# A change to a kernel

A Trainium2 kernel in raw Bass. Each change is traced through the code before it is run; then its result is given, and at the end why.

## The inputs

From the reference program:

~~~python
D_MODEL = 1024
BATCH = 1
SEQ = 256
DEPTH = 2
D_CONV_A = 512
CONV_A_WIDTH = 3
D_CONV_B = 512
CONV_B_WIDTH = 31
N_HEADS = 16
HEAD_DIM = 64
D_ATTN = N_HEADS * HEAD_DIM
BLOCK_Q = 128
N_GROUPS = 4
EXPERTS_PER_GROUP = 8
N_EXPERTS = N_GROUPS * EXPERTS_PER_GROUP
TOP_K = 2
D_EXPERT = 512
ROW_CHUNK = 256
LN_EPS = 1e-5
DEEPNORM_ALPHA = (2 * DEPTH) ** 0.25
DEEPNORM_BETA = (8 * DEPTH) ** -0.25
N_EVEN = (DEPTH + 1) // 2
N_ODD = DEPTH // 2
D_IN_EVEN = 3 * D_CONV_A + 2 * D_CONV_B
D_MIX_EVEN = D_CONV_A + D_CONV_B
RMS_EPS = 1e-6
ROPE_THETA = 500000.0
SSD_HEAD_DIM = 64
SSD_D_INNER = D_MODEL
SSD_HEADS = SSD_D_INNER // SSD_HEAD_DIM
SSD_GROUPS = 4
SSD_D_STATE = 128
SSD_CONV = 4
SSD_CHUNK = 256
SSD_CONV_DIM = SSD_D_INNER + 2 * SSD_GROUPS * SSD_D_STATE
DIL_PAIRS = ((128, 1), (512, 4), (2048, 16))
DIL_HEAD_DIM = 64
DIL_HEADS_PER_GROUP = 8
DIL_HEADS = DIL_HEADS_PER_GROUP * len(DIL_PAIRS)
DIL_QKV = DIL_HEADS * DIL_HEAD_DIM
MOBA_HEAD_DIM = 64
def setup_inputs(seed=0):
    out = dict(first_inputs(seed))
    for name, value in second_inputs(seed + 1).items():
        if name != "x":
            out[name + "_2"] = value
    return out
def setup_inputs(seed=0):
    import zlib
    import numpy as np
    out = dict(_drawn_inputs(seed))
    spreads = {}
    factors = {'even_conv_b_bias': 3.97,
     'even_norm_b_b': 7.411,
     'router_group_b': 8.0,
     'router_expert_b': 6.291,
     'even_conv_b_2': 6.188,
     'even_q_norm_2': 8.0,
     'even_k_norm_2': 8.0,
     'odd_norm_w_2': 5.751,
     'odd_q_norm_2': 8.0,
     'odd_k_norm_2': 8.0}
    for name, (base, spread) in spreads.items():
        noise = np.random.default_rng([zlib.crc32(name.encode()), seed]).standard_normal(out[name].shape)
        drawn = base * np.exp(spread * noise) if base else spread * noise
        out[name] = jnp.asarray(drawn.astype(out[name].dtype))
    for name, factor in factors.items():
        out[name] = (out[name] * factor).astype(out[name].dtype)
    return out
~~~

## The kernel

This version passes the check below. Parts that the changes do not touch are left out, as marked.

~~~python
from contextlib import ExitStack
import numpy as np
import concourse.bass as bass
from concourse import mybir
F32 = mybir.dt.float32
I32 = mybir.dt.int32
ALU = mybir.AluOpType
ACT = mybir.ActivationFunctionType
AX = mybir.AxisListType.X
P = 128
TOK = 256
D = 1024
KT = D // P
ALPHA = 4 ** 0.25
# ... lines 15 to 24 stand in the diff
HEAD_COLS = 384
# ... lines 26 to 32 stand in the diff
TURN = {name: n for n, name in enumerate(TURNS)}
def layout(items):
    at, out = 0, {}
    for name, n in items:
# ... lines 37 to 39 left out
CONST, CONST_WORDS = layout([
    ("ident", P), ("alpha", P), ("upto", P), ("ones", P), ("before", P), ("from_on", P),
    ("mean", P), ("iota", SLOTS), ("rev8", 8), ("rev4", 4), ("stick_mul", HEAD_COLS),
    ("stick_add", HEAD_COLS), ("ssd_add", HEAD_COLS), ("att_add", 4 * HEAD_COLS),
    ("cos", 16), ("sin", 16)])
PARAM, PARAM_WORDS = layout([
    ("conv_a", 4 * CONV_A), ("conv_b", 4 * CONV_B), ("conv_bb", 4), ("norm_g", 4), ("norm_b", 4),
    ("router_w", 2 * KT * 36), ("router_b", 72), ("dt_w", KT * 16), ("conv2_w", 64),
    ("conv2_b", 16), ("norm4", 8), ("norm5", 8), ("ssd_norm", 8), ("dt_b", 16), ("a_log", 16),
    ("d_skip", 16), ("qk4", 128), ("qk5", 128)])
def constants():
# ... lines 51 to 57 left out
    put("ident", row == col)
# ... lines 59 to 64 left out
    put("iota", np.broadcast_to(np.arange(SLOTS), (P, SLOTS)))
    put("rev8", np.broadcast_to(8 - np.arange(8), (P, 8)))
    put("rev4", np.broadcast_to(4 - np.arange(4), (P, 4)))
# ... lines 68 to 88 left out
def build(nc, a, out, first=0, last=5):
    on = range(first, last + 1)
# ... lines 91 to 98 left out
    with ctx:
# ... lines 100 to 102 left out
        def sem(name):
            if name not in sems:
                sems[name] = ctx.enter_context(nc.semaphore(name))
            return sems[name]
        ring = sb("ring", RING * SLOT_WORDS)
# ... lines 108 to 110 left out
        xT_w = sb("xT", KT * TOK)
        ln_w = sb("ln_rows", 2 * D)
        arena = sb("arena", ARENA)
        ps = ctx.enter_context(nc.psum_tensor("ps", [P, 8, 512], F32))
        def bank(b):
            return ps[:, b, :]
        def C(name):
            return con[:, CONST[name][0]:CONST[name][1]]
        def Q(name):
            return par[:, PARAM[name][0]:PARAM[name][1]]
        class Region:
            def __init__(self, at=0, whole=None, size=ARENA):
                self.at, self.whole, self.size = at, arena if whole is None else whole, size
            def __call__(self, words, pattern=None, **dims):
# ... lines 125 to 127 left out
                return v.rearrange(pattern, **dims) if pattern else v
        ident, ones = C("ident"), C("ones")
        x = x_w[:, :].rearrange("p (t c) -> p t c", t=2)
        xT = xT_w[:, :].rearrange("p (k t) -> p k t", k=KT)
        lnr = ln_w[:, :].rearrange("p (r c) -> p r c", r=2)
        slot8 = [ring[:, s * SLOT_WORDS:(s + 1) * SLOT_WORDS].rearrange("p (k n) -> p k n", k=8)
                 for s in range(RING)]
        slot4 = [ring[:, s * SLOT_WORDS:(s + 1) * SLOT_WORDS].rearrange("p (k n) -> p k n", k=4)
                 for s in range(RING)]
        sm = Region(whole=sb("small", 640), size=640)
        stats = sm(24, "p (t n s) -> p t n s", t=2, n=2)
        mv = sm(4, "p (t s) -> p t s", t=2)
        rstd = sm(2, "p (t s) -> p t s", t=2)
        lg = sm(72, "p (t n) -> p t n", t=2)
        gm = sm(2, "p (t n) -> p t n", t=2)
        ge = sm(8, "p (t n) -> p t n", t=2)
        gate = sm(2, "p (t n) -> p t n", t=2)
        g1h = sm(8, "p (t n) -> p t n", t=2)
        tie4 = sm(8, "p (t n) -> p t n", t=2)
        picked = sm(64, "p (t g j) -> p t g j", t=2, g=4)
        el = sm(16, "p (t n) -> p t n", t=2)
        tie8 = sm(16, "p (t n) -> p t n", t=2)
        top = sm(4, "p (n t o) -> p n t o", n=2, t=2)
        one_hot = sm(32, "p (n t j) -> p n t j", n=2, t=2)
        dexp = sm(2, "p (t n) -> p t n", t=2)
        w12 = sm(4, "p (n t o) -> p n t o", n=2, t=2)
        s8 = sm(16, "p (t n) -> p t n", t=2)
# ... lines 155 to 161 stand in the diff
        cnt_i = sb("cnt_i", 1, I32)
        root_w = sb("root_w", 3 * TOK)
        x_in = sem("x_in")
        const_in = sem("const_in")
        ln_in = sem("ln_in")
        w_in = [sem(f"w_in{s}") for s in range(RING)]
        chunk_done = sem("chunk_done")
# ... lines 169 to 172 left out
        def arrive(eng, g):
            eng.wait_ge(w_in[g % RING], 16 * (g // RING + 1))
        def wait_x(eng, stage):
            if stage == first:
                eng.wait_ge(x_in, 16)
            else:
                eng.wait_ge(x_ready, stage - first)
        class Steps:
            def __init__(self, eng, name):
                self.eng, self.sem, self.n = eng, sem(name), 0
# ... lines 183 to 185 left out
            def settle(self):
                if self.n:
                    self.eng.wait_ge(self.sem, self.n)
            def settle_but(self, n):
                self.eng.wait_ge(self.sem, self.n - n)
# ... lines 191 to 194 left out
        cv_mixT = r(KT * TOK, "p (k t) -> p k t", k=KT)
# ... lines 196 to 198 left out
        cv_sq = r(4 * TOK, "p (m t) -> p m t", m=4)
        cv_a = r(3 * 4 * TOK, "p (c m t) -> p c m t", c=3, m=4)
        cv_apad = r(4 * (TOK + CONV_A - 1), "p (m t) -> p m t", m=4)
# ... lines 202 to 213 stand in the diff
        sk_qk = r(2 * KT * TOK, "p (k t) -> p k t", k=2 * KT)
        sk_v = r(2 * D, "p (t c) -> p t c", t=2)
        sk_az = r(2 * HEAD_COLS, "p (b c) -> p b c", b=2)
# ... lines 217 to 243 left out
        at_qkT = r(KT * TOK, "p (k t) -> p k t", k=KT)
# ... lines 245 to 253 left out
        def stat(n0, n, **dims):
            return at_stat[:, n0:n0 + n].rearrange(
                "p (g t h) -> p g t h" if "g" in dims else "p (t h) -> p t h", **dims)
# ... lines 257 to 271 left out
        up_v = a["expert_w_up"].rearrange("l e (k p) n -> l e p k n", p=P)
        down_v = a["expert_w_down"].rearrange("l e (k p) n -> l e p k n", p=P)
# ... lines 274 to 294 left out
        def _(sp):
            sp.dma_start(x, a["x"][0].rearrange("(t p) c -> p t c", p=P)).then_inc(x_in, 16)
            def load(g, wide, src):
                if g >= RING:
# ... lines 299 to 334 stand in the diff
                else:
                    for n, (wide, src) in enumerate(streamed(stage)):
                        load(base[stage] + n, wide, src)
            sp.wait_ge(x_ready, len(on))
            sp.dma_start(out_v, x).then_inc(sem("out_stored"), 16)
            sp.wait_ge(sem("out_stored"), 16)
        @block.gpsimd
        def _(pool):
            pool.wait_ge(const_in, 32)
            for n, stage in enumerate(on):
                if stage <= MOE1:
# ... lines 346 to 348 left out
                    for k, v in enumerate((a[f"ln_{kind}_g"], a[f"ln_{kind}_b"])):
                        pool.dma_start(lnr[:, k, :], v[stage // 2:stage // 2 + 1, :]
                                       .broadcast_to([P, D])).then_inc(ln_in, 16)
                if stage == STICK:
                    for h in range(SB_HEADS):
# ... lines 354 to 356 left out
                        pool.tensor_tensor(sk_spm[:, h % 2, :], sk_sp[:, h % 2, :],
                                           C("stick_mul"), ALU.mult).then_inc(sem("sk_spm"), 1)
        @block.tensor
        def _(pe):
            def transposes(name, src):
                for b in range(4):
                    t, kk = b // 2, b % 2
                    for j in range(4):
                        k = 4 * kk + j
                        ins = pe.transpose(bank(b)[:, j * P:(j + 1) * P],
                                           src[:, t, k * P:(k + 1) * P], ident)
# ... lines 368 to 370 left out
            def channels(g, b0):
                arrive(pe, g)
                w = slot8[g % RING]
                for m in range(4):
                    o = ps[:, b0 + m // 2, (m % 2) * TOK:(m % 2 + 1) * TOK]
                    for k in range(KT):
                        ins = pe.matmul(o, w[:, k, m * P:(m + 1) * P], xT[:, k, :],
                                        start=(k == 0), stop=(k == KT - 1))
                ins.then_inc(chunk_done, 1)
            def tokens(g, b0):
# ... lines 381 to 386 left out
                ins.then_inc(chunk_done, 1)
# ... lines 388 to 392 left out
            def output(g0, n_chunks, mixT, scale):
                residual(scale)
                for c in range(n_chunks):
                    arrive(pe, g0 + c)
                    w = slot4[(g0 + c) % RING]
                    for t in range(2):
                        for n in range(2):
                            for k in range(4):
                                ins = pe.matmul(
                                    bank(2 * t + n), mixT[:, 4 * c + k, t * P:(t + 1) * P],
                                    w[:, k, n * 512:(n + 1) * 512], start=False,
                                    stop=(c == n_chunks - 1 and k == 3), skip_group_check=True)
                    ins.then_inc(chunk_done, 1)
            def conv_mixers():
# ... lines 407 to 419 left out
                for m in range(4):
                    ins = pe.matmul(ps[:, 0, 0:TOK], C("mean"), cv_g[:, m, :],
# ... lines 422 to 424 left out
                for m in range(4):
                    ins = pe.matmul(ps[:, 1, 0:TOK], C("mean"), cv_sq[:, m, :],
# ... lines 427 to 430 left out
                output(g + 5, 2, cv_mixT, C("alpha"))
            def moe_round(tag, rnd, first_g, chunk, arrived):
                def s(name):
                    return sem(f"{tag}_{name}")
                def gather(half):
                    for k in range(4):
                        for t in range(2):
                            kk = 4 * half + k
                            ins = pe.matmul(ps[:, 6 + half, k * P:(k + 1) * P],
                                            x[:, t, kk * P:(kk + 1) * P],
# ... lines 441 to 486 stand in the diff
                                            yg[:, n * 512:(n + 1) * 512], start=False,
                                            stop=False, skip_group_check=True)
                    ins.then_inc(s("scattered"), 1)
            def experts(stage, layer):
# ... lines 491 to 493 left out
                rw = Q("router_w").rearrange("p (l k n) -> p l k n", l=2, k=KT)
                for t in range(2):
                    for k in range(KT):
                        ins = pe.matmul(ps[:, 4, t * 36:(t + 1) * 36], xT[:, k, t * P:(t + 1) * P],
                                        rw[:, layer, k, :], start=(k == 0), stop=(k == KT - 1))
                ins.then_inc(sem("logits"), 1)
                residual(C("alpha"))
                pe.wait_ge(sem("chosen"), layer_no(stage))
                pe.matmul(ps[:, 5, 0:32], C("before"), s32[:, 0, :], start=True, stop=True)
                pe.matmul(ps[:, 5, 32:64], ones, s32[:, 0, :], start=True, stop=False)
                pe.matmul(ps[:, 5, 32:64], C("before"), s32[:, 1, :], start=False, stop=True)
                pe.matmul(ps[:, 5, 64:96], ones, s32[:, 0, :], start=True, stop=False)
                pe.matmul(ps[:, 5, 64:96], ones, s32[:, 1, :], start=False, stop=True)\
                    .then_inc(sem("ranked"), 1)
                b0 = base[stage]
                def arrived(eng, i, j):
                    g = b0 + j
                    eng.wait_ge(w_in[g % RING], i * 16 + 16 * (g // RING + 1))
                moe_round(f"m{layer}", 0, b0, chunk_done, arrived)
# ... lines 513 to 524 stand in the diff
                transposes("x2", x)
                wait_T("x2")
                for c in range(4):
                    if c >= 2:
# ... lines 529 to 534 left out
                def z(h):
# ... lines 536 to 539 left out
                    k = sk_qk[p0:p0 + 64, KT + h // 2, :]
# ... lines 541 to 543 left out
                def later(h):
                    pe.wait_ge(sem("sk_spm"), h + 1)
                    b, m = 2 + h % 2, sk_spm[:, h % 2, :]
                    pe.matmul(ps[:, b, 0:TOK], C("from_on"), m[:, 0:TOK], start=True, stop=False,
                              skip_group_check=True)
                    pe.matmul(ps[:, b, P:TOK], ones, m[:, TOK:HEAD_COLS], start=False, stop=True,
                              skip_group_check=True)
                    pe.matmul(ps[:, b, TOK:HEAD_COLS], C("from_on"), m[:, TOK:HEAD_COLS],
                              start=True, stop=True).then_inc(sem("sk_later"), 1)
                def mix(h):
# ... lines 554 to 557 left out
                    pe.matmul(ps[p0:p0 + 64, b, 0:TOK], sk_v[:, 0, h * 64:(h + 1) * 64],
                              w[:, 0:TOK], start=True, stop=False, skip_group_check=True)
                    pe.matmul(ps[p0:p0 + 64, b, P:TOK], sk_v[:, 1, h * 64:(h + 1) * 64],
                              w[:, TOK:HEAD_COLS], start=False, stop=True,
                              skip_group_check=True).then_inc(sem("sk_o"), 1)
# ... lines 563 to 569 left out
                pe.wait_ge(sem("sk_oT"), KT)
# ... lines 571 to 626 left out
            def ssd_dilated():
# ... lines 628 to 669 left out
                def run_sum(h):
# ... lines 671 to 673 left out
                    pe.matmul(o, av[:, 0, h:h + 1].broadcast_to([P, P]),
                              con[:, CONST["upto"][0]:CONST["ones"][1]], start=True, stop=False,
                              skip_group_check=True)
                    pe.matmul(ps[:, 4 + h % 2, P:TOK], av[:, 1, h:h + 1].broadcast_to([P, P]),
                              C("upto"), start=False, stop=True,
                              skip_group_check=True).then_inc(sem("ss_sum"), 1)
# ... lines 680 to 707 left out
            def block_attention():
# ... lines 709 to 726 left out
                output(g + 8, 2, mixT12, ident)
# ... lines 728 to 733 left out
        def _(act):
            step = Steps(act, "act_step")
            roots = [0]
            def move_T(name, dst, scale=1.0):
                for b in (0, 2):
                    act.wait_ge(transposed, 4 * turn[name] + b + 1)
                    act.activation(dst[:, 0:4, (b // 2) * P:(b // 2 + 1) * P],
                                   bank(b).rearrange("p (k c) -> p k c", k=4), ACT.Copy,
                                   scale=scale).then_inc(moved_T, 1)
            def done(g):
                act.wait_ge(chunk_done, g + 1)
# ... lines 745 to 752 left out
            def conv_mixers():
# ... lines 754 to 758 left out
                for c in range(3):
                    done(g + 2 + c)
                    act.activation(cv_a[:, c].rearrange("p (b m) t -> p b (m t)", b=2),
                                   two_banks(4 + 2 * (c % 2)), ACT.Copy)\
# ... lines 763 to 765 left out
                for m in range(4):
                    act.activation(cv_mixT[:, 4 + m, :], cv_g[:, m, :], ACT.Silu,
                                   bias=Q("norm_b")[:, m:m + 1], scale=Q("norm_g")[:, m:m + 1])\
                        .then_inc(sem("cv_mixed"), 1)
                root(2)
# ... lines 771 to 792 stand in the diff
                act.activation(ge, ge_m, ACT.Exp).then_inc(sem("g_exp"), 1)
                act.wait_ge(sem("gap"), layer_no(stage))
                act.activation(dexp[:, :, 0], gap, ACT.Exp).then_inc(sem("d_exp"), 1)
                moe_round(f"m{layer}", 0, chunk_done, base[stage])
# ... lines 797 to 805 stand in the diff
                move_T("x2", xT)
                for c in range(4):
                    done(g + c)
                    act.activation(sk_qk[:, 4 * c:4 * c + 4].rearrange("p (b m) t -> p b (m t)", b=2),
                                   two_banks(4 + 2 * (c % 2)), ACT.Copy,
                                   scale=0.125 if c < 2 else 1.0).then_inc(sem("sk_qk"), 1)
                for c in range(2):
                    done(g + 4 + c)
                    act.activation(sk_v[:, :, c * 512:(c + 1) * 512], two_banks(4 + 2 * c),
                                   ACT.Copy).then_inc(sem("sk_v"), 1)
# ... lines 816 to 831 left out
                def move_o(pr):
                    act.wait_ge(sem("sk_o"), 2 * pr + 2)
                    act.activation(sk_mixT[:, pr, :], ps[:, 4 + pr % 2, 0:TOK], ACT.Copy)\
# ... lines 835 to 843 left out
            def attention(grp, g, lse):
                def squares(n, b):
                    act.wait_ge(chunk_done, n + 1)
# ... lines 847 to 851 left out
                act.wait_ge(chunk_done, g + 2)
                act.activation(at_v, two_banks(2), ACT.Copy).then_inc(sem("at_v"), 1)
# ... lines 854 to 888 left out
            def ssd_dilated():
# ... lines 890 to 897 left out
                for c in range(4):
                    done(g + c)
                    for m in range(4):
                        src = ps[:, 4 + 2 * (c % 2) + m // 2, (m % 2) * TOK:(m % 2 + 1) * TOK]
# ... lines 902 to 908 left out
                for m in range(16):
                    act.wait_ge(sem("ss_conv"), m + 1)
                    act.activation(xa[:, m, :], xa[:, m, :], ACT.Silu).then_inc(sem("ss_silu"), 1)
                for c in range(2):
                    done(g + 4 + c)
                    act.activation(ss_z[:, :, c * 512:(c + 1) * 512], two_banks(4 + 2 * c),
                                   ACT.Silu).then_inc(sem("ss_z"), 1)
# ... lines 916 to 938 left out
            def block_attention():
# ... lines 940 to 943 left out
                for c in range(2):
                    done(g + 6 + c)
                    act.activation(at_g5[:, :, c * 512:(c + 1) * 512], two_banks(4 - 2 * c),
                                   ACT.Silu).then_inc(sem("at_g"), 1)
# ... lines 948 to 955 left out
        def _(dve):
# ... lines 957 to 973 left out
            def inv_root(o, i, scale, eps):
                n = int(np.prod(o.shape[1:]))
                dims = {2: "p (a) -> p a", 3: "p (a b) -> p a b"}[len(o.shape)]
# ... lines 977 to 1004 left out
            def taps(src, dst, w, n, bias=None):
                for k in range(n):
                    for m in range(4):
# ... lines 1008 to 1016 left out
                        else:
                            ins = dve.tensor_scalar(dst[:, m, :], src[:, m, 0:TOK],
                                                    w[:, m * n:m * n + 1], None, mul)
                        step.add(ins)
            def conv_mixers():
# ... lines 1022 to 1025 left out
                dve.wait_ge(chunk_done, g + 2)
# ... lines 1027 to 1035 left out
                dve.sem_inc(sem("cv_convolved"), 1)
# ... lines 1037 to 1043 left out
                step.run(dve.tensor_tensor(
                    cv_g, cv_g, ps[:, 0:1, 0:TOK].broadcast_to([P, 4, TOK]), sub))
# ... lines 1046 to 1048 left out
                dve.tensor_tensor(cv_g, cv_g, cv_rstd.unsqueeze(1).broadcast_to([P, 4, TOK]), mul)\
                    .then_inc(sem("cv_normed"), 1)
                dve.wait_ge(chunk_done, g + 7)
                layer_norm(CONV)
            def first_max(values, n, rev, vmax, one):
                tie = (tie4 if n == 4 else tie8)
                rv = rev.unsqueeze(1).broadcast_to([P, 2, n])
                step.run(dve.tensor_reduce(vmax, values, AX, ALU.max))
                step.run(dve.tensor_tensor(tie, values, vmax.unsqueeze(2).broadcast_to([P, 2, n]),
                                           eq))
                step.run(dve.tensor_tensor(tie, tie, rv, mul))
                step.run(dve.tensor_reduce(gidx, tie, AX, ALU.max))
                step.run(dve.tensor_tensor(one, rv, gidx.unsqueeze(2).broadcast_to([P, 2, n]), eq))
# ... lines 1062 to 1095 stand in the diff
                dve.wait_ge(sem("logits"), no)
                rb = Q("router_b")[:, 36 * layer:36 * layer + 36]
                step.run(dve.tensor_tensor(lg, ps[:, 4, 0:72].rearrange("p (t n) -> p t n", t=2),
                                           rb.unsqueeze(1).broadcast_to([P, 2, 36]), add))
                gmax = gm[:, :, 0]
                first_max(lg[:, :, 0:4], 4, C("rev4"), gmax, g1h)
                dve.tensor_tensor(ge_m, lg[:, :, 0:4], gm.broadcast_to([P, 2, 4]), sub)\
                    .then_inc(sem("shifted"), 1)
                step.run(dve.tensor_tensor(
                    picked, lg[:, :, 4:36].rearrange("p t (g j) -> p t g j", g=4),
                    g1h.unsqueeze(3).broadcast_to([P, 2, 4, 8]), mul))
                step.run(dve.tensor_reduce(el, picked.rearrange("p t g j -> p t j g"), AX, add))
                first_max(el, 8, C("rev8"), top[:, 0, :, 0], one_hot[:, 0])
                step.run(dve.scalar_tensor_tensor(el, one_hot[:, 0], -3e38, el, mul, add))
                first_max(el, 8, C("rev8"), top[:, 1, :, 0], one_hot[:, 1])
# ... lines 1111 to 1113 left out
                four = [P, 2, 4, 8]
                def spread(o, i):
                    return dve.tensor_tensor(o.rearrange("p t (g j) -> p t g j", g=4),
                                             g1h.unsqueeze(3).broadcast_to(four),
                                             i.unsqueeze(2).broadcast_to(four), mul)
# ... lines 1119 to 1127 left out
                step.run(dve.tensor_tensor(w8, one_hot[:, 0], w12[:, 0].broadcast_to([P, 2, 8]),
                                           mul))
                step.run(dve.tensor_tensor(tie8, one_hot[:, 1], w12[:, 1].broadcast_to([P, 2, 8]),
                                           mul))
                step.run(dve.tensor_tensor(w8, w8, tie8, add))
                step.run(spread(wt32, w8))
                step.run(dve.memset(rankm, -1.0))
                dve.wait_ge(sem("ranked"), no)
                step.run(dve.scalar_tensor_tensor(
                    rankm[:, :, 0:32], ps[:, 5, 0:64].rearrange("p (t n) -> p t n", t=2), 1.0,
                    s32, add, mul))
                step.run(dve.tensor_scalar(rankm[:, :, 0:32], rankm[:, :, 0:32], -1.0, None, add))
                step.run(dve.tensor_reduce(cnt_f, ps[:, 5, 64:96], AX, ALU.max))
                dve.tensor_copy(cnt_i[:, :], cnt_f).then_inc(sem(f"m{layer}_counted"), 1)
                moe_round(f"m{layer}", 0, chunk_done, base[stage])
# ... lines 1143 to 1157 stand in the diff
                move_T("x2", xT)
                def soft(h):
                    dve.wait_ge(sem("sk_l"), h + 1)
# ... lines 1161 to 1165 left out
                def logs(h):
# ... lines 1167 to 1172 left out
                    dve.scalar_tensor_tensor(sk_arg[:, h % 2, :], sk_d[:, h % 2, :], 0.0,
                                             C("stick_add"), ALU.min, add)\
# ... lines 1175 to 1180 left out
                dve.wait_ge(chunk_done, g + 8)
                layer_norm(STICK)
            def rms_norm(no):
                dve.wait_ge(sem("h_sq"), 2 * no)
                inv_root(rstd[:, :, 0], mv[:, :, 0], 1.0 / D, RMS_EPS)
                dve.tensor_tensor(at_h, x, rstd.broadcast_to([P, 2, D]), mul)\
                    .then_inc(sem("h_ready"), 1)
            def attention(grp, out_g, gains, mask, lse):
# ... lines 1189 to 1193 left out
                for w, b in ((0, 4), (1, 6)):
                    v = at_qk[:, :, 512 * w:512 * w + 512].rearrange("p t (h d) -> p t h d", d=64)
                    step.run(dve.tensor_tensor(
                        v, two_banks(b).rearrange("p t (h d) -> p t h d", d=64),
                        at_ss[:, :, 8 * w:8 * w + 8].unsqueeze(3).broadcast_to(heads), mul))
                    gain = gains[:, 64 * w:64 * w + 64].unsqueeze(1).unsqueeze(1)
                    step.run(dve.tensor_tensor(v, v, gain.broadcast_to(heads), mul))
# ... lines 1201 to 1210 left out
                dve.sem_inc(sem("at_qk"), 1)
# ... lines 1212 to 1250 left out
            def ssd_dilated():
# ... lines 1252 to 1284 left out
                for u in range(4):
                    dve.wait_ge(sem("ss_turned"), u + 1)
                    dve.tensor_copy(ss_x[:, u // 2, (u % 2) * 512:(u % 2 + 1) * 512],
                                    bank(2 + u % 2)).then_inc(sem("ss_x"), 1)
# ... lines 1289 to 1300 left out
                dve.sem_inc(sem("ss_xdt"), 1)
# ... lines 1302 to 1366 left out
            def finish(chunks):
                dve.wait_ge(chunk_done, chunks)
                dve.tensor_copy(x.rearrange("p t (n c) -> p (t n) c", n=2), ps[:, 0:4, :])\
                    .then_inc(x_ready, 1)
            def block_attention():
# ... lines 1372 to 1384 left out
                dve.sem_inc(sem("at_gated"), 1)
# ... lines 1386 to 1445 left out
~~~

## The check

Each version is built for the chip and then run in the instruction-level simulator with its race detector on. The run must end, and the outputs must be finite and agree with the reference within bounds. A version can fail by a data race, a semaphore race, a deadlock, NaN or inf, wrong values, a read of memory that it has not written, or a refusal by the build. The simulator fills memory that was never written with NaN and refuses most reads of bytes that still belong to an earlier tile.

## Change 1, to the kernel above

~~~diff
--- before.py
+++ after.py
@@ -15,10 +15,12 @@
 LN_EPS, RMS_EPS = 1e-5, 1e-6
 NEG = -1e30
 EXPERTS, GROUPS, PER_GROUP = 32, 4, 8
-PAIRS = EXPERTS // 2
-SLOTS = 64
+QUAD = 4
+QUADS = EXPERTS // QUAD
+SLOTS = P // QUAD
 ROUNDS = TOK // SLOTS
 FFN = 512
+QUAD_CHUNKS = 3 * QUAD
 SB_HEADS = 16
 SSD_HEADS = 16
 CONV_A, CONV_B = 3, 31
@@ -26,7 +28,7 @@
 RING = 6
 SLOT_WORDS = 4096
 ARENA = 15800
-STAGE_CHUNKS = [7, 6 * PAIRS, 8, 6 * PAIRS, 19, 10]
+STAGE_CHUNKS = [7, QUAD_CHUNKS * QUADS, 8, QUAD_CHUNKS * QUADS, 19, 10]
 BASE = [sum(STAGE_CHUNKS[:n]) for n in range(len(STAGE_CHUNKS))]
 CONV, MOE0, STICK, MOE1, SSD, MOBA = range(6)
 TURNS = ["x0", "x1", "x2", "x3", "h4", "y4", "qk0", "qk1", "qk2", "h5", "qk3", "qk4"]
@@ -155,7 +157,7 @@
         w8 = sm(16, "p (t n) -> p t n", t=2)
         s32 = sm(64, "p (t n) -> p t n", t=2)
         wt32 = sm(64, "p (t n) -> p t n", t=2)
-        rankm = sm(68, "p (t n) -> p t n", t=2)
+        rankm = sm(72, "p (t n) -> p t n", t=2)
         cnt_f = sm(1)
         ge_m = sm(8, "p (t n) -> p t n", t=2)
         gap, gidx = sm(2), sm(2)
@@ -202,12 +204,13 @@
         cv_y = r(4 * TOK, "p (m t) -> p m t", m=4)
         cv_rstd = r(TOK)
         r = Region()
-        pick = r(2 * 2 * SLOTS, "p (t e s) -> p t e s", t=2, e=2)
-        pick_w = r(2 * 2 * SLOTS, "p (t e s) -> p t e s", t=2, e=2)
+        pick = r(2 * P, "p (t e s) -> p t e s", t=2, e=QUAD)
+        pick_w = r(2 * P, "p (t e s) -> p t e s", t=2, e=QUAD)
         back = r(TOK)
         xg = r(KT * P, "p (k s) -> p k s", k=KT)
-        sg = r(2 * 4 * SLOTS, "p (e c) -> p e c", e=2)
-        hid = r(4 * P, "p (k s) -> p k s", k=4)
+        sg = r(2 * P, "p (b c) -> p b c", b=2)
+        hid = r(2 * P, "p (b c) -> p b c", b=2)
+        hidT = r(QUAD * P, "p (e c) -> p e c", e=QUAD)
         yg = r(D)
         r = Region()
         sk_mixT = r(KT * TOK, "p (k t) -> p k t", k=KT)
@@ -299,36 +302,36 @@
                     sp.wait_ge(chunk_done, g - RING + 1)
                 dst = (slot8 if wide == 8 else slot4)[g % RING]
                 sp.dma_start(dst, src).then_inc(w_in[g % RING], 16)
-            def expert_chunk(layer, pair, j):
-                if j < 4:
-                    return 8, up_v[layer, 2 * pair + j // 2, :, :, (j % 2) * FFN:(j % 2 + 1) * FFN]
-                return 4, down_v[layer, 2 * pair + j - 4]
+            def expert_chunk(layer, quad, j):
+                if j < 2 * QUAD:
+                    return up_v[layer, quad * QUAD + j // 2, :, 4 * (j % 2):4 * (j % 2) + 4, :]
+                return down_v[layer, quad * QUAD + (j - 2 * QUAD)]
             def experts(stage, layer):
                 b0 = base[stage]
-                for j in range(6):
-                    load(b0 + j, *expert_chunk(layer, 0, j))
-                with sp.Fori(1, PAIRS) as i:
-                    for j in range(6):
+                for j in range(QUAD_CHUNKS):
+                    load(b0 + j, 4, expert_chunk(layer, 0, j))
+                with sp.Fori(1, QUADS) as i:
+                    for j in range(QUAD_CHUNKS):
                         g = b0 + j
-                        sp.wait_ge(chunk_done, i * 6 + (g - RING + 1))
-                        wide, src = expert_chunk(layer, i, j)
-                        sp.dma_start((slot8 if wide == 8 else slot4)[g % RING], src)\
+                        sp.wait_ge(chunk_done, i * QUAD_CHUNKS + (g - RING + 1))
+                        sp.dma_start(slot4[g % RING], expert_chunk(layer, i, j))\
                             .then_inc(w_in[g % RING], 16)
                 sp.wait_ge(sem(f"m{layer}_counted"), 1)
                 n = sp.value_load(cnt_i[0:1, :], min_val=0, max_val=TOK)
+                more_chunk = sem(f"m{layer}_more_chunk")
                 with sp.If(n > SLOTS):
-                    sp.wait_ge(chunk_done, b0 + 6 * PAIRS)
-                    def pair(i):
-                        for j in range(6):
-                            wide, src = expert_chunk(layer, i, j)
-                            sp.dma_start((slot8 if wide == 8 else slot4)[(b0 + j) % RING], src)\
-                                .then_inc(sem(f"m{layer}_more_in"), 16)
-                    pair(0)
-                    for rnd in range(ROUNDS - 1):
-                        with sp.Fori(0 if rnd else 1, PAIRS) as i:
-                            sp.wait_ge(sem(f"m{layer}_more_scattered"), i + rnd * PAIRS)
-                            pair(i)
-                    sp.wait_ge(sem(f"m{layer}_more_scattered"), (ROUNDS - 1) * PAIRS)
+                    sp.wait_ge(chunk_done, b0 + QUAD_CHUNKS * QUADS)
+                    with sp.Fori(0, ROUNDS - 1) as rnd:
+                        with sp.If(n - rnd * SLOTS > SLOTS):
+                            with sp.Fori(0, QUADS) as i:
+                                for j in range(QUAD_CHUNKS):
+                                    if j == RING:
+                                        sp.wait_ge(more_chunk, rnd * (QUAD_CHUNKS * QUADS)
+                                                   + i * QUAD_CHUNKS + RING)
+                                    sp.dma_start(slot4[(b0 + j) % RING], expert_chunk(layer, i, j))\
+                                        .then_inc(sem(f"m{layer}_more_in"), 16)
+                                sp.wait_ge(more_chunk, rnd * (QUAD_CHUNKS * QUADS)
+                                           + i * QUAD_CHUNKS + QUAD_CHUNKS)
             for stage in on:
                 if stage in (MOE0, MOE1):
                     experts(stage, stage // 2)
@@ -441,46 +444,63 @@
                                             pick[:, t].rearrange("p e s -> p (e s)"),
                                             start=(t == 0), stop=(t == 1))
                     ins.then_inc(s("gathered"), 1)
-                n1, n2 = (PAIRS + 1) * rnd, PAIRS * rnd
+                n1, n2 = rnd * (QUADS + 1), rnd * QUADS
                 pe.wait_ge(s("picked"), n1 + 1)
                 gather(1)
                 gather(0)
-                with pe.Fori(0, PAIRS) as i:
-                    pe.wait_ge(s("xg_moved"), i * 2 + (2 * n1 + 2))
-                    for e in range(2):
+                with pe.Fori(0, QUADS) as i:
+                    def up(e):
+                        if e >= 2:
+                            pe.wait_ge(s("hidden_turned"), i * QUAD + (n2 * QUAD + e - 1))
                         for half in range(2):
                             j = 2 * e + half
                             arrived(pe, i, j)
-                            w = slot8[(first_g + j) % RING]
-                            for m in range(4):
-                                c = (4 * half + m) * SLOTS
-                                for k in range(KT):
-                                    ins = pe.matmul(ps[:, 4 + e, c:c + SLOTS],
-                                                    w[:, k, m * P:(m + 1) * P],
-                                                    xg[:, k, e * SLOTS:(e + 1) * SLOTS],
-                                                    start=(k == 0), stop=(k == KT - 1))
+                            w = slot4[(first_g + j) % RING]
+                            for k in range(4):
+                                for q in range(QUAD):
+                                    ins = pe.matmul(
+                                        ps[q * SLOTS:(q + 1) * SLOTS, 4 + e % 2, 0:TOK]
+                                        .rearrange("p (g n) -> p g n", g=2),
+                                        xg[:, 4 * half + k, e * SLOTS:(e + 1) * SLOTS],
+                                        w[:, k, :].rearrange("p (g n) -> p g n", g=2)
+                                        [:, :, q * P:(q + 1) * P],
+                                        start=(j % 2 == 0 and k == 0), stop=(j % 2 == 1 and k == 3),
+                                        skip_group_check=True)
                             ins.then_inc(chunk, 1)
+                    def turn_hidden(e):
+                        pe.wait_ge(s("hidden"), i * QUAD + (n2 * QUAD + e + 1))
+                        pe.transpose(ps[:, 4 + e % 2, 0:P], hid[:, e % 2, :],
+                                     ident).then_inc(s("turning"), 1)
+                    pe.wait_ge(s("xg_moved"), i * 2 + (n1 * 2 + 2))
+                    for e in range(QUAD):
+                        up(e)
+                        if e:
+                            turn_hidden(e - 1)
                     pe.wait_ge(s("weighted"), i + (n2 + 1))
+                    pe.wait_ge(s("hidden_turned"), i * QUAD + (n2 * QUAD + QUAD - 1))
                     for t in range(2):
-                        ins = pe.transpose(ps[:, 6, t * P:(t + 1) * P],
+                        ins = pe.transpose(ps[:, 4, t * P:(t + 1) * P],
                                            pick_w[:, t].rearrange("p e s -> p (e s)"), ident)
                     ins.then_inc(s("turned"), 1)
                     pe.wait_ge(s("picked"), i + (n1 + 2))
                     gather(1)
-                    pe.wait_ge(s("back_moved"), i + (n2 + 1))
                     gather(0)
-                    pe.wait_ge(s("hidden"), i * 2 + (2 * n2 + 2))
-                    for e in range(2):
-                        arrived(pe, i, 4 + e)
-                        w = slot4[(first_g + 4 + e) % RING]
+                    turn_hidden(QUAD - 1)
+                    pe.wait_ge(s("xg_moved"), i * 2 + (n1 * 2 + 4))
+                    pe.wait_ge(s("hidden_turned"), i * QUAD + (n2 * QUAD + QUAD))
+                    for e in range(QUAD):
+                        arrived(pe, i, 2 * QUAD + e)
+                        w = slot4[(first_g + 2 * QUAD + e) % RING]
                         for n in range(2):
                             for k in range(4):
-                                ins = pe.matmul(ps[e * SLOTS:(e + 1) * SLOTS, 4 + n, :],
-                                                hid[:, k, e * SLOTS:(e + 1) * SLOTS],
+                                ins = pe.matmul(ps[e * SLOTS:(e + 1) * SLOTS, 6 + n, :],
+                                                hidT[:, e, k * SLOTS:(k + 1) * SLOTS],
                                                 w[:, k, n * 512:(n + 1) * 512],
-                                                start=(k == 0), stop=(k == 3))
+                                                start=(k == 0), stop=(k == 3),
+                                                skip_group_check=True)
                         ins.then_inc(chunk, 1)
-                    pe.wait_ge(s("yg_moved"), i * 2 + (2 * n2 + 2))
+                    pe.wait_ge(s("yg_moved"), i * 2 + (n2 * 2 + 2))
+                    pe.wait_ge(s("back_moved"), i + (n2 + 1))
                     for t in range(2):
                         for n in range(2):
                             ins = pe.matmul(bank(2 * t + n), back[:, t * P:(t + 1) * P],
@@ -513,12 +533,14 @@
                 pe.wait_ge(sem(f"m{layer}_counted"), 1)
                 n = pe.value_load(cnt_i[0:1, :], min_val=0, max_val=TOK)
                 with pe.If(n > SLOTS):
-                    for rnd in range(ROUNDS - 1):
-                        def more(eng, i, j):
-                            if j == 0:
-                                eng.wait_ge(sem(f"m{layer}_more_in"),
-                                            i * 96 + 96 * (rnd * PAIRS + 1))
-                        moe_round(f"m{layer}_more", rnd, b0, sem(f"m{layer}_more_chunk"), more)
+                    with pe.Fori(0, ROUNDS - 1) as rnd:
+                        with pe.If(n - rnd * SLOTS > SLOTS):
+                            def more(eng, i, j):
+                                if j % RING == 0:
+                                    eng.wait_ge(sem(f"m{layer}_more_in"),
+                                                rnd * (16 * QUAD_CHUNKS * QUADS)
+                                                + i * (16 * QUAD_CHUNKS) + 16 * (j + RING))
+                            moe_round(f"m{layer}_more", rnd, b0, sem(f"m{layer}_more_chunk"), more)
             def stick_breaking():
                 g = base[STICK]
                 wait_x(pe, STICK)
@@ -771,22 +793,29 @@
             def moe_round(tag, rnd, chunk, first_chunk):
                 def s(name):
                     return sem(f"{tag}_{name}")
-                n1, n2 = (PAIRS + 1) * rnd, PAIRS * rnd
+                n1, n2 = rnd * (QUADS + 1), rnd * QUADS
                 def move_xg(count):
                     act.wait_ge(s("gathered"), count)
                     act.activation(xg[:, 4:8, :], ps[:, 7, :].rearrange("p (k s) -> p k s", k=4),
                                    ACT.Copy).then_inc(s("xg_moved"), 1)
-                move_xg(2 * n1 + 1)
-                with act.Fori(0, PAIRS) as i:
-                    for e in range(2):
-                        act.wait_ge(chunk, i * 6 + (first_chunk + 2 * e + 2))
-                        act.activation(sg[:, e, :], ps[:, 4 + e, 0:4 * SLOTS], ACT.Silu)\
-                            .then_inc(s("silu"), 1)
+                move_xg(n1 * 2 + 1)
+                with act.Fori(0, QUADS) as i:
+                    def move_hidden(e):
+                        act.wait_ge(s("turning"), i * QUAD + (n2 * QUAD + e + 1))
+                        act.activation(hidT[:, e, :], ps[:, 4 + e % 2, 0:P],
+                                       ACT.Copy).then_inc(s("hidden_turned"), 1)
+                    for e in range(QUAD):
+                        act.wait_ge(chunk, i * QUAD_CHUNKS + (first_chunk + 2 * e + 2))
+                        act.activation(sg[:, e % 2, :], ps[:, 4 + e % 2, 0:P],
+                                       ACT.Silu).then_inc(s("silu"), 1)
+                        if e:
+                            move_hidden(e - 1)
                     act.wait_ge(s("turned"), i + (n2 + 1))
-                    act.activation(back, ps[:, 6, 0:TOK], ACT.Copy).then_inc(s("back_moved"), 1)
-                    move_xg(i * 2 + (2 * n1 + 3))
-                    act.wait_ge(chunk, i * 6 + (first_chunk + 6))
-                    act.activation(yg[:, 0:512], bank(4), ACT.Copy).then_inc(s("yg_moved"), 1)
+                    act.activation(back, ps[:, 4, 0:TOK], ACT.Copy).then_inc(s("back_moved"), 1)
+                    move_xg(i * 2 + (n1 * 2 + 3))
+                    move_hidden(QUAD - 1)
+                    act.wait_ge(chunk, i * QUAD_CHUNKS + (first_chunk + QUAD_CHUNKS))
+                    act.activation(yg[:, 0:512], bank(6), ACT.Copy).then_inc(s("yg_moved"), 1)
             def experts(stage, layer):
                 move_T(f"x{stage}", xT)
                 act.wait_ge(sem("shifted"), layer_no(stage))
@@ -797,9 +826,10 @@
                 act.wait_ge(sem(f"m{layer}_counted"), 1)
                 n = act.value_load(cnt_i[0:1, :], min_val=0, max_val=TOK)
                 with act.If(n > SLOTS):
-                    for rnd in range(ROUNDS - 1):
-                        moe_round(f"m{layer}_more", rnd, sem(f"m{layer}_more_chunk"),
-                                  6 * PAIRS * rnd)
+                    with act.Fori(0, ROUNDS - 1) as rnd:
+                        with act.If(n - rnd * SLOTS > SLOTS):
+                            moe_round(f"m{layer}_more", rnd, sem(f"m{layer}_more_chunk"),
+                                      rnd * (QUAD_CHUNKS * QUADS))
                 root(2)
             def stick_breaking():
                 g = base[STICK]
@@ -1062,34 +1092,34 @@
             def moe_round(tag, rnd, chunk, first_chunk):
                 def s(name):
                     return sem(f"{tag}_{name}")
-                n1, n2 = (PAIRS + 1) * rnd, PAIRS * rnd
-                places = C("iota").unsqueeze(1).unsqueeze(1).broadcast_to([P, 2, 2, SLOTS])
-                def choose(pair2):
-                    rk = rankm[:, :, pair2].unsqueeze(3).broadcast_to([P, 2, 2, SLOTS])
+                n1, n2 = rnd * (QUADS + 1), rnd * QUADS
+                dims = [P, 2, QUAD, SLOTS]
+                places = C("iota").unsqueeze(1).unsqueeze(1).broadcast_to(dims)
+                def choose(four):
+                    rk = rankm[:, :, four].unsqueeze(3).broadcast_to(dims)
                     dve.tensor_tensor(pick, places, rk, eq).then_inc(s("picked"), 1)
                 def move_xg(count):
                     dve.wait_ge(s("gathered"), count)
                     dve.tensor_copy(xg[:, 0:4, :], ps[:, 6, :].rearrange("p (k s) -> p k s", k=4))\
                         .then_inc(s("xg_moved"), 1)
-                choose(slice(0, 2))
-                move_xg(2 * n1 + 2)
-                with dve.Fori(0, PAIRS) as i:
-                    dve.wait_ge(s("gathered"), i * 2 + (2 * n1 + 2))
-                    wt = wt32[:, :, bass.ds(i * 2, 2)].unsqueeze(3)\
-                        .broadcast_to([P, 2, 2, SLOTS])
+                choose(slice(0, QUAD))
+                move_xg(n1 * 2 + 2)
+                with dve.Fori(0, QUADS) as i:
+                    dve.wait_ge(s("gathered"), i * 2 + (n1 * 2 + 2))
+                    wt = wt32[:, :, bass.ds(i * QUAD, QUAD)].unsqueeze(3).broadcast_to(dims)
                     dve.tensor_tensor(pick_w, pick, wt, mul).then_inc(s("weighted"), 1)
                     dve.wait_ge(s("weighted"), i + (n2 + 1))
-                    choose(bass.ds(i * 2 + 2, 2))
-                    for e in range(2):
-                        dve.wait_ge(s("silu"), i * 2 + (2 * n2 + e + 1))
-                        dve.tensor_tensor(hid[:, :, e * SLOTS:(e + 1) * SLOTS],
-                                          sg[:, e].rearrange("p (k s) -> p k s", k=4),
-                                          ps[:, 4 + e, 4 * SLOTS:].rearrange(
-                                              "p (k s) -> p k s", k=4), mul)\
+                    choose(bass.ds(i * QUAD + QUAD, QUAD))
+                    for e in range(QUAD):
+                        dve.wait_ge(s("silu"), i * QUAD + (n2 * QUAD + e + 1))
+                        if e >= 2:
+                            dve.wait_ge(s("turning"), i * QUAD + (n2 * QUAD + e - 1))
+                        dve.tensor_tensor(hid[:, e % 2, :], sg[:, e % 2, :],
+                                          ps[:, 4 + e % 2, P:TOK], mul)\
                             .then_inc(s("hidden"), 1)
-                    move_xg(i * 2 + (2 * n1 + 4))
-                    dve.wait_ge(chunk, i * 6 + (first_chunk + 6))
-                    dve.tensor_copy(yg[:, 512:], bank(5)).then_inc(s("yg_moved"), 1)
+                    move_xg(i * 2 + (n1 * 2 + 4))
+                    dve.wait_ge(chunk, i * QUAD_CHUNKS + (first_chunk + QUAD_CHUNKS))
+                    dve.tensor_copy(yg[:, 512:], bank(7)).then_inc(s("yg_moved"), 1)
             def experts(stage, layer):
                 no = layer_no(stage)
                 move_T(f"x{stage}", xT)
@@ -1143,15 +1173,16 @@
                 dve.wait_ge(sem(f"m{layer}_counted"), 1)
                 n = dve.value_load(cnt_i[0:1, :], min_val=0, max_val=TOK)
                 with dve.If(n > SLOTS):
-                    dve.wait_ge(sem(f"m{layer}_scattered"), PAIRS)
-                    for rnd in range(ROUNDS - 1):
-                        dve.tensor_scalar(rankm, rankm, -float(SLOTS), None, add)\
-                            .then_inc(sem(f"m{layer}_more_lowered"), 1)
-                        dve.wait_ge(sem(f"m{layer}_more_lowered"), rnd + 1)
-                        moe_round(f"m{layer}_more", rnd, sem(f"m{layer}_more_chunk"),
-                                  6 * PAIRS * rnd)
-                    dve.wait_ge(sem(f"m{layer}_more_scattered"), PAIRS * (ROUNDS - 1))
-                dve.wait_ge(sem(f"m{layer}_scattered"), PAIRS)
+                    dve.wait_ge(sem(f"m{layer}_scattered"), QUADS)
+                    with dve.Fori(0, ROUNDS - 1) as rnd:
+                        with dve.If(n - rnd * SLOTS > SLOTS):
+                            dve.tensor_scalar(rankm, rankm, -float(SLOTS), None, add)\
+                                .then_inc(sem(f"m{layer}_more_lowered"), 1)
+                            dve.wait_ge(sem(f"m{layer}_more_lowered"), rnd + 1)
+                            moe_round(f"m{layer}_more", rnd, sem(f"m{layer}_more_chunk"),
+                                      rnd * (QUAD_CHUNKS * QUADS))
+                            dve.wait_ge(sem(f"m{layer}_more_scattered"), rnd * QUADS + QUADS)
+                dve.wait_ge(sem(f"m{layer}_scattered"), QUADS)
                 layer_norm(stage)
             def stick_breaking():
                 g = base[STICK]
~~~

### Trace

1. The diff, hunk by hunk.
 - Constants: pairs become quads. `QUAD=4`, `QUADS=8`, `SLOTS=32`, `ROUNDS=8`, `QUAD_CHUNKS=12`; an expert stage stays at 96 chunks.
 - `rankm` grows from 68 to 72 words.
 - Arena: `pick`, `pick_w`, `sg` and `hid` are reshaped and `hidT` is new.
 - SP: all expert chunks use `slot4`, 12 per quad; the extra rounds sit in `Fori` and `If`, with waits on `more_chunk`.
 - PE `moe_round`: up matmuls go to banks 4/5 by quadrant, hidden transposes to banks 4/5, the pick transpose to bank 4, down to banks 6/7.
 - PE extra rounds: a new `more` wait on `more_in`.
 - ACT: `move_hidden`, `back` from bank 4, `yg` from bank 6.
 - DVE: `choose` over four experts, `hid` double-buffered, `yg` from bank 7; `_scattered` waits count to 8.

2. Space. The small region sums to 513 of 640 words, and `rankm` has 36 columns per `t`. The last `choose(bass.ds(i * QUAD + QUAD, QUAD))` at i=7 reads columns 32 to 35, which `dve.memset(rankm, -1.0)` fills. The MoE arena takes 256+256+256+1024+256+256+512+1024 = 3840 of 15800 words. Both fit.

3. Are the shapes consistent? An up chunk is `up_v[layer, e, :, 4*half:4*half+4, :]`, [128, 4, 1024], or 4096 words, one slot. The matmul has M=32 from `xg[..., e*32:(e+1)*32]` and N=256, and its output starts at partition 32q. Partition 32q+s thus holds FFN columns 128q to 128q+127, gate in 0:128 and up in 128:256. The transpose gives `hidT[c, e, 32q+s]`, and the down matmul with `hidT[:, e, k * SLOTS:(k + 1) * SLOTS]` matches `(k p)` of `down_v`. The values agree.

4. Do the `start` flags spoil the sums? The first half at k=0 starts one group in each 32-partition quadrant. The Trainium skill's PSUM page puts the zero region at bank × written quadrants, so the four q groups are independent. They accumulate through `j % 2 == 1 and k == 3`. In the down phase each e owns one quadrant too. That is sound.

5. Banks 4/5 over one trip, i=0, n2=0. `up(0)` fills bank 4; ACT's silu waits for its chunk; DVE waits `silu` 1, then raises `hidden` to 1. `turn_hidden(0)` waits `hidden` 1 before it writes bank 4. `up(2)` waits `hidden_turned` 1 and `up(3)` waits 2. The pick transposes into bank 4 wait `hidden_turned` 3, by when ACT has moved e=2 out. The next trip's `up(0)` follows `back_moved` i+1, and its `up(1)` follows `hidden_turned` 4. No collision appears here.

6. Banks 6/7. The gather in trip i overwrites them after the previous trip's `yg_moved` 2i. The down matmuls wait `xg_moved` 2i+4, which covers ACT's read of bank 7 and DVE's read of bank 6. Closed.

7. SBUF reuse. `sg[:, 0]` is rewritten for e=2 after `move_hidden(0)` waited `turning` 1, which itself follows `hidden` 1. DVE rewrites `hid[:, 0]` at e=2 after `turning` 1. At the next trip's e=0, the silu wait follows ACT's `turning` 4. `hidT` is rewritten only after a `turning` that PE issues behind the down matmuls; the tensor page has matmuls complete in program order. `xg` is rewritten after `gathered`, behind every up matmul. All are ordered.

8. Can the loop stall? ACT runs silu 0, silu 1, move 0, silu 2, move 1, silu 3, move 2, back, xg, move 3, yg. PE runs up 0, up 1, turn 0, up 2, turn 1, up 3, turn 2, pick turn, gathers, turn 3, down. DVE produces `hidden` e after each silu, and its e=2 wait needs only `turning` 1. Each wait has an earlier producer.

9. Weights in round 0. Does PE wait for the fill it is about to read? The callback passed to `moe_round` lies outside every hunk and still reads `eng.wait_ge(w_in[g % RING], i * 16 + 16 * (g // RING + 1))`. The old quantity was 6 chunks per trip on a ring of 6, so one fill, 16 counts, per slot per trip. Now there are 12 chunks per trip, hence two fills, 32 counts.

10. Numbers for MOE0, `b0 = 7`, slot 1. It receives chunk 1 (total 16), 7 (32), 13 (48), 19 (64), 25 (80).
 - i=0, j=0: g=7, wait 32, right.
 - i=0, j=6: g=13, wait 48, right.
 - i=1, j=0: this needs chunk 19, total 64; the wait is 16+32 = 48, already met by chunk 13.
 - i=1, j=6: needs 80, waits 64.
 - i=7, j=0: needs 32+224 = 256, waits 144. The gap grows by 16 each trip.

11. Does another line order PE after chunk 19's DMA? SP issues it after `sp.wait_ge(chunk_done, i * QUAD_CHUNKS + (g - RING + 1))`, 12+2 = 14, when chunk 13 (j=6) is consumed. This orders the DMA after the old read, not the new read after the DMA. PE then passes j=7 to 11, whose waits concern slots 2, 3, 4, 5 and 0 at their own i=0 fills. `xg_moved`, `yg_moved` and `back_moved` come from ACT and DVE, neither of which waits on chunk 19. So PE's first matmul of trip 1 reads `slot4[1]` with no order against the DMA that writes it. The DMA page says that only the full increment shows the data has landed.

12. Later consequence: SP can refill a slot after PE's unordered use while the earlier fill is in flight, so two DMAs may share one `w_in` semaphore and one buffer. That would be a semaphore hazard, but it is met after the read in step 11. Stale weights would also give wrong finite values.

13. Extra rounds. `more` waits rnd·1536 + i·192 + 96 at j=0 and +192 at j=6. SP issues six DMAs, waits `more_chunk` +6, issues six more, then waits +12. These counts were converted correctly. The DVE wait `rnd * QUADS + QUADS` matches eight scatters per round, and `rankm` is lowered once per round.

14. Weighing. The compute chain and its banks hold. The unchanged `arrived` factor `i * 16` leaves every round-0 weight read from i=1 on unordered with its load, on all schedules and in both expert layers. The race detector is expected to name the DMA write and PE read of a ring slot first. The semaphore overlap of step 12 and wrong values rank below it.

Verdict before the run: it fails with a data race (chance of passing: 3 in 100).

### Result

The version failed with a data race.

~~~text
RaceCondition: Single-core race (core 0)
READ(ring) without proper synchronization with prior op WRITE(ring) that updates w_in1 to 64, but this READ only waited on w_in1 >= 48. The prior op is SDMA packets on HWDGE queue of SP (qSPDynamicHW) engines 0,1,2,3,4,5,6,7,8,9,10,11,12,13,14,15 (#20 on engine 0).
Prior Instruction I-101 :  SP DMACopy out=[dt.float32@ring_set+4096:[[24576, 128], [1024, 4], [1, 1024]], R64[SP_bcreg0_lo:SP_bcreg0_hi]] in=[dt.float32@in_expert_w_up_set:R[SP_tmp_99][[1024, 128], [131072, 4], [1, 1024]], R64[SP_bcreg0_lo:SP_bcreg0_hi]] queue=qSPDynamicHW mode=Copy oob_is_err=True cce_op=AluOpType.bypass single_packet=False ant_dge_precooked=True  update:S[w_in1]+=16
Current Instruction I-1053 :  PE Matmult wait:S[w_in1]>=R[PE_tmp_1050] out=[dt.float32@ps_set+2048:[[4096, 32], [1, 256]]] in=[dt.float32@ring_set+4096:[[24576, 128], [512, 2], [1, 128]], dt.float32@arena_set+768:[[15800, 128], [1, 32]]] start_tensor_calc=True stop_tensor_calc=False tile_size=(128, 32) tile_position=(0, 0) 
~~~

## Trying a fix

Steps 9 to 11 found it: the message's PE Matmult at trip 1, `j = 0` waits `w_in1 >= 48`, while chunk 19's DMACopy raises it to 64. A repair needs 32 counts per slot per trip in the printed `arrived`; `more` already converts its counts.

~~~diff
--- before.py
+++ after.py
@@ -529,5 +529,6 @@
                 def arrived(eng, i, j):
                     g = b0 + j
-                    eng.wait_ge(w_in[g % RING], i * 16 + 16 * (g // RING + 1))
+                    eng.wait_ge(w_in[g % RING], i * (16 * QUAD_CHUNKS // RING)
+                                + 16 * (g // RING + 1))
                 moe_round(f"m{layer}", 0, b0, chunk_done, arrived)
                 pe.wait_ge(sem(f"m{layer}_counted"), 1)
~~~

The wait becomes 64 for chunk 19 and 256 for slot 1 at trip 7 of MOE0, matching its fills. Each count comes from a DMA that SP issues after an earlier chunk is consumed, so no deadlock follows. SP's `chunk_done` wait then proves the earlier fill landed, which also closes step 12. The remaining risk is a fault hidden behind the first, in the extra rounds or in left-out lines; the printed bank and buffer orders appear closed. Chance of passing: 86 in 100.

The patched version passed the check.

The pass confirms that the stride of 32 closes the reported race, and no second fault shows; the patched version was not run on a chip. The patch cures the fault: the wait names the fill that is read, with no order beyond that. It gives up nothing of the change. `more` already counts 192 per quad, so no other printed place needs mending. Whether the extra rounds ran is not shown.

## Why change 1 failed

The deciding rule is the Trainium skill's DMA page: data is known to have landed only once the full increment has arrived. So, where nothing else orders the read after the load, a wait on a slot semaphore has to name the total that includes the fill about to be read. Before the change, six chunks per trip on a ring of six made one fill of 16 the right stride. A chip could multiply by stale or partly loaded weights (not run).

The trace in hindsight. The verdict before the run was right. Steps 9 to 11 decided it and hold: the unconverted factor, the totals for chunk 19 and the absence of another ordering line. The space sums of step 2 recount to 3840 arena words. Step 12's shared-semaphore hazard was not reported and was not run separately; the patched version removes its cause, since PE now waits for the right fill before `chunk_done` lets SP refill. The pass supports, in the simulator only, the closures of steps 4 to 8. The extra-round counts of step 13 add up in the printed code, but the pass does not show whether those rounds ran.

To carry over. When a change alters how many chunks a loop trip puts through a fixed ring, recompute the per-trip stride of every wait on the slot semaphores, including waits in helpers outside the diff, at the second trip. Where each fill adds 16 and every trip fills each slot equally often, the stride is 16 times the fills of a slot per trip.
